# A change to a kernel

A Trainium2 kernel in raw Bass. Each change is traced through the code before it is run; then its result is given, and at the end why.

## The inputs

From the reference program:

~~~python
D_MODEL = 1024
BATCH = 1
SEQ = 512
DEPTH = 2
DEC_BATCH = 1
DEC_SEQ = 32
PAST_LEN = 256
CHUNK = 64
A_PAST_CHUNKS = 8
N_HEADS_A = 8
HEAD_DIM_A = 64
REL_MIN = -(CHUNK - 1)
REL_MAX = 2 * CHUNK
N_REL = REL_MAX - REL_MIN + 1
N_HEADS_B = 4
HEAD_K_B = 64
HEAD_V_B = 128
GATE_RANK = 16
GATE_NORM = 16.0
CONV_W = 31
D_FF = 4 * D_MODEL
N_AB_LAYERS = (DEPTH + 1) // 2
N_C_LAYERS = DEPTH // 2
EPS = 1e-6
WA = N_HEADS_A * HEAD_DIM_A
KB = N_HEADS_B * HEAD_K_B
VB = N_HEADS_B * HEAD_V_B
P_AB = 3 * WA + 2 * KB + 2 * VB + GATE_RANK
kernel_name = "chunk_band_gla_conformer_hybrid_step"
_drawn_inputs = setup_inputs
def setup_inputs(seed: int = 0) -> dict:
    key = jax.random.key(seed)
    ks = jax.random.split(key, 32)
    def nrm(k, shape, scale):
        return jax.random.normal(k, shape, jnp.float32) * scale
    la_len = min(A_PAST_CHUNKS * CHUNK, PAST_LEN)
    return {
        "x_prompt": nrm(ks[0], (BATCH, SEQ, D_MODEL), 1.0),
        "x_sample": nrm(ks[1], (DEC_BATCH, DEC_SEQ, D_MODEL), 1.0),
        "cache_a_k": nrm(ks[2], (N_AB_LAYERS, DEC_BATCH, la_len, N_HEADS_A, HEAD_DIM_A), 1.0),
        "cache_a_v": nrm(ks[3], (N_AB_LAYERS, DEC_BATCH, la_len, N_HEADS_A, HEAD_DIM_A), 1.0),
        "state_b": nrm(ks[4], (N_AB_LAYERS, DEC_BATCH, N_HEADS_B, HEAD_K_B, HEAD_V_B), 0.5),
        "cache_c": nrm(ks[5], (N_C_LAYERS, DEC_BATCH, CONV_W - 1, D_MODEL), 0.5),
        "norm_mix_g": 1.0 + nrm(ks[6], (DEPTH, D_MODEL), 0.02),
        "norm_ffn_g": 1.0 + nrm(ks[7], (DEPTH, D_MODEL), 0.02),
        "w_in_ab": nrm(ks[8], (N_AB_LAYERS, D_MODEL, P_AB), D_MODEL ** -0.5),
        "a_q_norm_g": 1.0 + nrm(ks[9], (N_AB_LAYERS, HEAD_DIM_A), 0.02),
        "a_k_norm_g": 1.0 + nrm(ks[10], (N_AB_LAYERS, HEAD_DIM_A), 0.02),
        "a_rel_bias": nrm(ks[11], (N_AB_LAYERS, N_HEADS_A, N_REL), 0.5),
        "b_gate_w_up": nrm(ks[12], (N_AB_LAYERS, GATE_RANK, KB), GATE_RANK ** -0.5),
        "b_gate_b": nrm(ks[13], (N_AB_LAYERS, KB), 0.1),
        "b_out_norm_g": 1.0 + nrm(ks[14], (N_AB_LAYERS, HEAD_V_B), 0.02),
        "w_out_ab": nrm(ks[15], (N_AB_LAYERS, D_MODEL, D_MODEL), D_MODEL ** -0.5),
        "c_w_pw1": nrm(ks[16], (N_C_LAYERS, D_MODEL, 2 * D_MODEL), D_MODEL ** -0.5),
        "c_b_pw1": nrm(ks[17], (N_C_LAYERS, 2 * D_MODEL), 0.02),
        "c_w_dw": nrm(ks[18], (N_C_LAYERS, CONV_W, D_MODEL), CONV_W ** -0.5),
        "c_b_dw": nrm(ks[19], (N_C_LAYERS, D_MODEL), 0.02),
        "c_ln_g": 1.0 + nrm(ks[20], (N_C_LAYERS, D_MODEL), 0.02),
        "c_ln_b": nrm(ks[21], (N_C_LAYERS, D_MODEL), 0.02),
        "c_w_pw2": nrm(ks[22], (N_C_LAYERS, D_MODEL, D_MODEL), D_MODEL ** -0.5),
        "c_b_pw2": nrm(ks[23], (N_C_LAYERS, D_MODEL), 0.02),
        "w_ffn_up": nrm(ks[24], (DEPTH, D_MODEL, D_FF), D_MODEL ** -0.5),
        "w_ffn_down": nrm(ks[25], (DEPTH, D_FF, D_MODEL), D_FF ** -0.5),
    }
def setup_inputs(seed=0):
    import zlib
    import numpy as np
    out = dict(_drawn_inputs(seed))
    spreads = {}
    factors = {'a_q_norm_g': 111.813,
     'b_out_norm_g': 16.531,
     'c_b_dw': 3.75,
     'c_ln_g': 141.157,
     'c_ln_b': 126.556,
     'c_b_pw2': 96.759,
     'norm_ffn_g': 5.043,
     'a_rel_bias': 4.889}
    for name, (base, spread) in spreads.items():
        noise = np.random.default_rng([zlib.crc32(name.encode()), seed]).standard_normal(out[name].shape)
        drawn = base * np.exp(spread * noise) if base else spread * noise
        out[name] = __import__('jax').numpy.asarray(drawn.astype(out[name].dtype))
    for name, factor in factors.items():
        out[name] = (out[name] * factor).astype(out[name].dtype)
    return out
~~~

## The kernel

This version passes the check below. Parts that the changes do not touch are left out, as marked.

~~~python
from contextlib import ExitStack
import concourse.bass as bass
from concourse import mybir
F32 = mybir.dt.float32
F32R = mybir.dt.float32r
ACT = mybir.ActivationFunctionType
ALU = mybir.AluOpType
AX = mybir.AxisListType
P = 128
D = 1024
KT = D // P
SEQ, DEC = 512, 32
TOK = SEQ + DEC
HALF = TOK // 2
TT = SEQ // P
NF = 4 * D // D
# ... lines 17 to 19 left out
PAST = 256
NREL = 192
RANK = 16
CONV = 31
PAD = CONV - 1
CW = SEQ + PAD + DEC + 2
# ... lines 26 to 29 left out
U_IN, U_OUT, U_FFN0 = 0, 12, 16
U_PW1 = U_FFN0 + 8 * NF
# ... lines 32 to 35 left out
X_MIX0, X_CAT, X_FFN0, X_MIX1, X_PW2, X_FFN1 = (8 * n for n in range(6))
V_MIX, V_FFN, V_B1, V_BDW, V_LNG, V_LNB, V_B2, V_GB, V_ON, V_QG, V_KG = 0, 16, 32, 48, 56, 64, 72, 80, 82, 83, 84
V_N = 85
T_Q, T_K, T_V, T_QB, T_KB, T_VB, T_GB = 0, 4, 8, 12, 14, 16, 20
N_PROJ = 24
def tile0(u):
    return 8 + 2 * u + (2 if u >= U_PW2 else 0)
def levels():
    return [64 >> n for n in range(7)]
def hybrid_kernel(nc, x_prompt, x_sample, cache_a_k, cache_a_v, state_b, cache_c, norm_mix_g, norm_ffn_g,
# ... lines 46 to 52 left out
    def sem(name):
        return ctx.enter_context(nc.semaphore(name))
    resid = sb(ctx, "resid", [P, KT, TOK])
# ... lines 56 to 70 left out
    vecs = sb(ctx, "vecs", [P, V_N])
# ... lines 72 to 81 left out
    sumsq = sb(ctx, "sumsq", [P, TOK])
    rstd = sb(ctx, "rstd", [P, CW])
    xn = sb(ctx, "xn", [P, 3, TOK])
    small = sb(ctx, "small", [P, 16])
    with ExitStack() as over:
        x_h = sb(over, "x_h", [P, KT, TOK], F32R)
        x_l = sb(over, "x_l", [P, KT, TOK], F32R)
        xf_h = sb(over, "xf_h", [P, KT, TOK], F32R)
        odd_h = sb(over, "odd_h", [P, KT, TOK], F32R)
        xf_l = sb(over, "xf_l", [P, KT, TOK], F32R)
# ... lines 92 to 107 left out
    with ExitStack() as over:
# ... lines 109 to 113 left out
        with ExitStack() as mix:
# ... lines 115 to 121 left out
            with ExitStack() as part:
                ck_rows = sb(part, "ck_rows", [P, 2, HA * DA])
                cv_rows = sb(part, "cv_rows", [P, 2, HA * DA])
                bias = sb(part, "bias", [P, 2, 512])
# ... lines 126 to 132 left out
        with ExitStack() as mix:
            glu = sb(mix, "glu", [P, KT, FW])
            cv = sb(mix, "cv", [P, KT, CW])
            sig = sb(mix, "sig", [P, 2, TOK])
# ... lines 137 to 141 left out
            ccn = sb(mix, "ccn", [PAD, 2, D])
        y_rows = sb(over, "y_rows", [P, 2, TT + 1, P])
        y_fin = sb(over, "y_fin", [P, 2, TOK])
    r_tok = xn[:, 0, :]
    gl_a, gl_b = xn[:, 0:2, :], xn[:, 2, :]
    lq, lone_q = (lq0, lq1), (sq[:, :, 0:TOK], lone_q1)
    ob_sqs = (sq[:, 0, 0:TOK], sq[:, 1, 0:TOK], xn[:, 1, :], xn[:, 2, :])
# ... lines 149 to 154 left out
    def slot(m):
        return ps[:, 2 * m:2 * m + 2, 0:HALF]
    def flat(m):
        return ps[:, 2 * m:2 * m + 2, :].rearrange("p a b -> p (a b)")
    def halves(ap):
        return ap.rearrange("p (a t) -> p a t", a=2)
    def sum_ps(n, w=HALF):
        return ps[:, 4 + 2 * n:6 + 2 * n, 0:w]
    def frames(c):
        return slice(c * P, c * P + (P if c < TT else DEC))
    def width(c):
        return P if c < TT else DEC
    x_landed = [sem(f"x_landed{c}") for c in range(TT + 1)]
    gains_landed, rows_landed = sem("gains_landed"), sem("rows_landed")
    late_landed = sem("late_landed")
    w_landed = [sem("w_landed0"), sem("w_landed1")]
    w_hi, w_lo = sem("w_hi"), sem("w_lo")
    consts = sem("consts")
    gains_T, gains_ready = sem("gains_T"), sem("gains_ready")
    r_ready = sem("r_ready")
    vec_T = sem("vec_T")
    vec_ready = sem("vec_ready")
    gemm_done = sem("gemm_done")
    slot_free = [sem("slot_free0"), sem("slot_free1")]
    sq_ready, sumsq_step, ms_ready, std_ready, rstd_ready = (sem(n) for n in (
        "sq_ready", "sumsq_step", "ms_ready", "std_ready", "rstd_ready"))
    xn_ready, xh_ready, xl_ready = sem("xn_ready"), sem("xh_ready"), sem("xl_ready")
    relu2_done, hidh_done, hidl_done = sem("relu2_done"), sem("hidh_done"), sem("hidl_done")
    wlr_hi, wlr_lo = sem("wlr_hi"), sem("wlr_lo")
    qk_sq_ready, qk_ms, qk_std, qk_norm = (sem(n) for n in ("qk_sq_ready", "qk_ms", "qk_std", "qk_norm"))
    rel_built, rel_stored, bias_landed, bias_ready = (sem(n) for n in (
        "rel_built", "rel_stored", "bias_landed", "bias_ready"))
    lr_done, lr_ready, gate_done, gate_abs, gate_min, gate_ln, bt_ready, eb_ready = (sem(n) for n in (
        "lr_done", "lr_ready", "gate_done", "gate_abs", "gate_min", "gate_ln", "bt_ready", "eb_ready"))
    rows_T = sem("rows_T")
    rows_out = [sem("rows_out_a"), sem("rows_out_v")]
    inverse_ready = sem("inverse_ready")
    silu_done, rows_made = sem("silu_done"), sem("rows_made")
    zeros_ready, lone_ready, lq1_ready, banks_zero, corners_ready = (sem(n) for n in (
        "zeros_ready", "lone_ready", "lq1_ready", "banks_zero", "corners_ready"))
    score_done, score_read, nmax_ready, exp_done, prob_ready, probT_done, probT_ready, o_done, o_copied = (
        sem(n) for n in ("score_done", "score_read", "nmax_ready", "exp_done", "prob_ready", "probT_done",
                         "probT_ready", "o_done", "o_copied"))
    lev_diff, lev_exp, lev_ready, kd_diff, kd_exp, kd_ready, kd_T, kd_rows_ready = (sem(n) for n in (
        "lev_diff", "lev_exp", "lev_ready", "kd_diff", "kd_exp", "kd_ready", "kd_T", "kd_rows_ready"))
    pairs_done, masked_done, pair_ready, kv_done, state_ready, ob_done, ob_ready = (sem(n) for n in (
        "pairs_done", "masked_done", "pair_ready", "kv_done", "state_ready", "ob_done", "ob_ready"))
    ob_sq, ob_gated, ob_ms, ob_std, ob_rstd, ob_spread, ob_cat = (sem(n) for n in (
        "ob_sq", "ob_gated", "ob_ms", "ob_std", "ob_rstd", "ob_spread", "ob_cat"))
    w_dw_hi, w_dw_lo, glu_hi, glu_lo, diag_ready, taps_done = (
        sem(n) for n in ("w_dw_hi", "w_dw_lo", "glu_hi", "glu_lo", "diag_ready", "taps_done"))
# ... lines 206 to 211 stand in the diff
    stored = sem("stored")
    def sum_flat(n):
        return ps[:, 4 + 2 * n:6 + 2 * n, :].rearrange("p a b -> p (a b)")
    def keys(n):
        return (n % 5 + 1) * P if n % 5 < TT else PAST + DEC
    def kd_bank(n):
        return 6 - 2 * n
# ... lines 219 to 231 left out
    def _(sp):
# ... lines 233 to 236 left out
        def load_parameters():
            for at, n, src in ((V_B1, 16, as_rows(c_b_pw1)), (V_BDW, 8, as_rows(c_b_dw)), (V_LNG, 8, as_rows(c_ln_g)),
                               (V_LNB, 8, as_rows(c_ln_b)), (V_B2, 8, as_rows(c_b_pw2)), (V_GB, 2, as_rows(b_gate_b)),
                               (V_ON, 1, b_out_norm_g)):
                sp.dma_start(vec_rows[at:at + n, :], src).then_inc(rows_landed, 16)
            for at, src in ((V_QG, a_q_norm_g), (V_KG, a_k_norm_g)):
                for b in range(2):
                    sp.dma_start(vec_rows[at:at + 1, b * DA:(b + 1) * DA], src).then_inc(rows_landed, 16)
# ... lines 245 to 250 left out
        def stream(u0, units, source, first=False):
            if first:
# ... lines 253 to 256 left out
            with sp.Fori(1 if first else 0, units // 2) as i:
                for s in range(2):
                    sp.wait_ge(w_lo, i * 2 + (u0 + s - 1))
                    sp.dma_start(w_raw[:, s], source(i * 2 + s)).then_inc(w_landed[s], 16)
        def columns(w, at=0):
            v = w_view(w)
            return lambda n: v[:, :, bass.ds(n * 256 + at, 256)]
        def ffn(layer, u0):
            for n, (way, c) in enumerate(FFN_ORDER):
                src = (columns(w_ffn_up[layer], c * D) if way == "up"
                       else columns(w_ffn_down[layer][c * D:(c + 1) * D, :]))
                stream(u0 + 4 * n, 4, src)
        stream(U_IN, 12, columns(w_in_ab[0]), first=True)
        sp.wait_ge(pairs_done, 10)
        stream(U_OUT, 4, columns(w_out_ab[0]))
        ffn(0, U_FFN0)
        stream(U_PW1, 8, columns(c_w_pw1[0]))
        stream(U_PW2, 4, columns(c_w_pw2[0]))
        ffn(1, U_FFN1)
# ... lines 276 to 284 left out
    def _(pool):
        steps = [0]
        def own(ins):
            ins.then_inc(p_step, 1)
            steps[0] += 1
            pool.wait_ge(p_step, steps[0])
# ... lines 291 to 297 left out
        own(pool.affine_select(out=ident[:], in_=ident[:], compare_op=ALU.not_equal, fill=1.0, base=0,
                               pattern=[[-1, P]], channel_multiplier=1))
# ... lines 300 to 313 left out
        def sum_squares(n, k, parity, first):
            pool.wait_ge(sq_ready, k + (8 * n + 1))
            if first:
                pool.tensor_copy(sumsq[:], sq[:, parity, 0:TOK]).then_inc(sumsq_step, 1)
            else:
                pool.wait_ge(sumsq_step, k + 8 * n)
                pool.tensor_tensor(sumsq[:], sumsq[:], sq[:, parity, 0:TOK], ALU.add).then_inc(sumsq_step, 1)
# ... lines 321 to 336 left out
        def load_bias(h):
            src = bass.AP(tensor=rel_dram.tensor, offset=h * P * 640 + P - 1, ap=[[640 - 1, P], [1, 512]])
            pool.dma_start(bias[:, h % 2, :], src).then_inc(bias_landed, 16)
            pool.wait_ge(bias_landed, 16 * (h + 1))
            pool.memset(bias[0:CHUNK, h % 2, 512 - CHUNK:512], NEG).then_inc(bias_ready, 1)
# ... lines 342 to 374 left out
        pool.wait_ge(gemm_done, tile0(U_PW1))
        pool.memset(glu[:, :, 0:PAD], 0.0).then_inc(glu_edges, 1)
        pool.tensor_copy(glu[:, :, PAD + SEQ:PAD + SEQ + PAD], cc_T[:]).then_inc(glu_edges, 1)
        pool.memset(glu[:, :, FW - 2:FW], 0.0).then_inc(glu_edges, 1)
        pool.wait_ge(slot_free[0], tile0(U_PW2) // 2)
        pool.wait_ge(slot_free[1], tile0(U_PW2) // 2)
# ... lines 381 to 385 left out
    def _(act):
        steps = [0]
        def own(ins):
            ins.then_inc(a_step, 1)
            steps[0] += 1
            act.wait_ge(a_step, steps[0])
        for at, src in ((V_MIX, norm_mix_g), (V_FFN, norm_ffn_g)):
            act.dma_start(vec_rows[at:at + 16, :], as_rows(src)).then_inc(gains_landed, 16)
        def split_hi(u, i, d):
            s = d % 2
            act.wait_ge(w_landed[s], i * 16 + 16 * (u // 2 + d // 2 + 1))
            if not (u == 0 and isinstance(i, int) and i == 0 and d < 2):
                act.wait_ge(gemm_done, i * 2 * 2 + (tile0(u + d - 2) + 2))
            act.activation(w_h[s][:], w_raw[:, s], ACT.Copy).then_inc(w_hi, 1)
        def phase(u0, units, evacuate, first=None):
            if first:
                for s in range(2):
                    split_hi(u0, 0, s + 1)
                    if s == 0:
                        first()
                    evacuate(0, s)
            with act.Fori(1 if first else 0, units // 2) as i:
                for s in range(2):
                    split_hi(u0, i, s + 1)
                    evacuate(i, s)
        def square(n, k, parity, ready, at):
            act.wait_ge(ready, at)
# ... lines 413 to 415 left out
        def resid_tile(k):
            return resid[:, k, :] if isinstance(k, int) else \
                resid[:, bass.ds(k, 1), :].rearrange("p o t -> p (o t)")
        def hi_gain(x0, xh, k, gain, ready, at):
            act.wait_ge(ready, at)
            act.activation(xh[:, k, :] if isinstance(k, int) else
                           xh[:, bass.ds(k, 1), :].rearrange("p o t -> p (o t)"), resid_tile(k), ACT.Copy,
                           scale=vecs[:, bass.ds(k + gain, 1)]).then_inc(xh_ready, 1)
        def frame_std(n):
            act.wait_ge(ms_ready, n + 1)
            act.activation(halves(sumsq[:]), sum_ps(0), ACT.Sqrt, bias=eps[:, 0:1]).then_inc(std_ready, 1)
        act.wait_ge(consts, 1)
        act.wait_ge(gains_ready, 1)
        for k in range(KT):
            hi_gain(0, x_h, k, V_MIX, slot_free[k % 2], k // 2 + 1)
            if k == 3:
                split_hi(0, 0, 0)
            square(0, k, k % 2, slot_free[k % 2], k // 2 + 1)
# ... lines 434 to 444 stand in the diff
                act.wait_ge(slot_free[m], i * 2 + (tile0(s) // 2 + 1))
                act.activation(qk_sq[:, bass.ds(t, 1), :], proj[:, bass.ds(t, 1), :], ACT.Square)\
                    .then_inc(qk_sq_ready, 1)
        def std_qk(i, s):
            act.wait_ge(qk_ms, i * 2 + (s + 1))
            act.wait_ge(qk_norm, i * 2 + (s + 2))
            act.activation(halves(sumsq[:]), sum_ps(s), ACT.Sqrt, bias=eps[:, 0:1]).then_inc(qk_std, 1)
        phase(0, 4, squares_qk, first=lambda: frame_std(0))
        phase(4, 6, std_qk)
# ... lines 454 to 456 left out
        for g in range(0, 17, 2):
            act.wait_ge(rows_T, g + 1)
            dst, src = rows_group(g)
            act.activation(dst, src, ACT.Copy).then_inc(rows_out[0], 1)
        def exp_scores(n):
# ... lines 462 to 464 left out
            act.activation(p, p, ACT.Exp, bias=small[0:M, 4 + b:5 + b], accum_out=small[0:M, 8 + b:9 + b])\
                .then_inc(exp_done, 1)
        def copy_probT(n):
# ... lines 468 to 472 left out
            ins = act.activation(prob_T[:, n % 2, 0:full], ps[:, 2 + n % 2, 0:full], ACT.Copy)
            if nk % P:
                ins = act.activation(prob_T[0:nk % P, n % 2, full:full + M], ps[0:nk % P, 2 + n % 2, full:full + M],
                                     ACT.Copy)
            ins.then_inc(probT_ready, 1)
        def copy_o(n):
# ... lines 479 to 481 left out
            act.activation(proj[b:b + DA, T_Q + h // 2, frames(c)], ps[b:b + DA, 4 + n % 2, 0:width(c)],
                           ACT.Copy).then_inc(o_copied, 1)
        def copy_lone_q(n):
            act.wait_ge(zeros_ready, 2 * (n + 1))
            for b in range(2):
                rows = slice(b * DKB, (b + 1) * DKB)
                ins = act.activation(lone_q[n][rows, b, :], proj[rows, T_QB + n, :], ACT.Copy)
            ins.then_inc(lone_ready, 1)
        def exp_decays(n):
            if n < 2:
                act.wait_ge(gate_done, n + 1)
                own(act.activation(halves(gl_a[:, n, :]), sum_ps(n), ACT.Abs, bias=vecs[:, V_GB + n:V_GB + n + 1]))
                act.activation(gl_a[:, n, :], gl_a[:, n, :], ACT.Exp, scale=-1.0).then_inc(gate_abs, 1)
            if n == 2:
                act.wait_ge(gate_abs, 2)
                act.activation(gl_a, gl_a, ACT.Ln, bias=1.0).then_inc(gate_ln, 1)
# ... lines 498 to 505 left out
            if 9 <= n < 23 and n % 2 == 1:
                l = (n - 9) // 2
                cols = slice(0, SEQ if l < 2 else TOK)
# ... lines 509 to 518 left out
        for n in range(2):
            act.wait_ge(kd_T, n + 1)
            src = kd_bank(n)
            act.activation(kd_rows[:, 0:TT, n * P:(n + 1) * P], ps[:, src, :].rearrange("p (c f) -> p c f", f=P),
                           ACT.Copy)
            act.activation(kd_rows[0:DEC, TT, n * P:(n + 1) * P], ps[0:DEC, src + 1, 0:P], ACT.Copy)\
# ... lines 525 to 529 left out
        def corners(d):
# ... lines 531 to 534 left out
            for n, w in enumerate(levels()[:3]):
                for j in range(0, M - w, 2 * w):
                    src = ps[j:j + w, n // 2, n % 2 * 256:n % 2 * 256 + 256].rearrange("p (b i) -> p b i", b=2)
                    ins = act.activation(masked[j:j + w, 6 * (d % 2), :, j + w:j + 2 * w], src[:, :, j + w:j + 2 * w],
                                         ACT.Copy, scale=DKB ** -0.5)
# ... lines 540 to 542 left out
        for m in range(20):
# ... lines 544 to 547 left out
            act.activation(proj[:, T_VB + h, frames(c)], ps[:, 4 + m % 2, 0:width(c)], ACT.Copy)\
# ... lines 549 to 558 left out
        for k in range(KT):
# ... lines 560 to 563 left out
            if k == 4:
                act.wait_ge(ob_ms, 1)
                act.activation(halves(rstd[:, 0:TOK]), sum_ps(0), ACT.Sqrt, bias=eps[:, 0:1])\
                    .then_inc(ob_std, 1)
            if k < 4:
                src = proj[:, T_Q + k, :]
            else:
# ... lines 571 to 583 stand in the diff
            base = 4 * 8 * layer + 8 * c
            def evacuate(i, s):
                for m in range(2):
                    act.wait_ge(slot_free[m], i * 2 + (tile0(u0 + s) // 2 + 1))
                    act.activation(relu2[:, m, :], relu[:, m, :], ACT.Square).then_inc(relu2_done, 1)
                    act.wait_ge(relu2_done, i * 4 + (base + 2 * s + m + 1))
                    act.activation(hid_h[c % 2][:, bass.ds(i * 4 + (2 * s + m), 1), :].rearrange("p o t -> p (o t)"),
                                   relu2[:, m, :], ACT.Copy).then_inc(hidh_done, 1)
            return evacuate
        def ffn(layer, u0, last):
            for n, (way, c) in enumerate(FFN_ORDER):
                u = u0 + 4 * n
                if way == "up":
                    phase(u, 4, hidden(layer, c, u), first=(lambda: frame_std(2 * layer + 1)) if c == 0 else None)
                elif c < NF - 1:
# ... lines 599 to 613 stand in the diff
            m = i * 2 + s
            for t in range(PE_TAPS):
                for part, w in ((diag_h, w_dw_h[:].bitcast(F32)), (diag_l, w_dw_l[:])):
                    w = w.rearrange("p k c -> p (k c)")
                    ins = act.activation(part[:, s, t, :], ident[:], ACT.Identity,
                                         scale=w[:, bass.ds(m * PE_TAPS + t, 1)])
            ins.then_inc(diag_ready, 1)
# ... lines 621 to 626 stand in the diff
                split_hi(U_PW1, i, s + 2)
                diagonals(i, s)
        gate(KT // 2 - 1, 0)
        split_hi(U_PW1, KT // 2 - 1, 2)
        diagonals(KT // 2 - 1, 0)
        act.wait_ge(taps_done, KT)
        diagonals(KT // 2 - 1, 1)
        gate(KT // 2 - 1, 1)
        act.wait_ge(taps_done, KT + 2)
        act.wait_ge(gemm_done, tile0(U_PW2) - 1)
        act.activation(ccn[:, 0, :], flat(0)[0:PAD, :], ACT.Copy).then_inc(slot_free[0], 1)
# ... lines 638 to 643 left out
        act.activation(rstd[:].rearrange("p (a t) -> p a t", a=2), sum_ps(1, CW // 2), ACT.Sqrt,
                       bias=eps[:, 0:1]).then_inc(cv_std, 1)
        for k in range(KT):
            act.wait_ge(cv_norm, k + 1)
            if k >= 3:
                act.wait_ge(xl_ready, X_PW2 + k - 2)
            for to, of in ((slice(0, SEQ), slice(0, SEQ)), (slice(SEQ, TOK), slice(SEQ + PAD, SEQ + PAD + DEC))):
                ins = act.activation(xn[:, k % 3, to], cv[:, k, of], ACT.Silu, scale=vecs[:, V_LNG + k:V_LNG + k + 1],
                                     bias=vecs[:, V_LNB + k:V_LNB + k + 1])
            ins.then_inc(cv_silu, 1)
            act.wait_ge(cv_silu, k + 1)
            act.activation(x_h[:, k, :], xn[:, k % 3, :], ACT.Copy).then_inc(xh_ready, 1)
        act.wait_ge(stored, 16 * 8)
        phase(U_PW2, 4, squares_of(3, U_PW2, V_FFN + 8))
        def y_out(u):
            for i in range(2):
                for s in range(2):
                    if u + 2 * i + s + 1 < U_END:
                        split_hi(u, i, s + 1)
                    for m in range(2):
# ... lines 664 to 668 left out
                        act.activation(y_rows[:, k % 2, 0:TT, :], b[:, 0:SEQ].rearrange("p (c f) -> p c f", f=P),
                                       ACT.Copy).then_inc(y_stage, 1)
                        act.activation(y_rows[0:DEC, k % 2, TT, :], b[0:DEC, 512:512 + P], ACT.Copy)\
                            .then_inc(y_stage, 1)
        ffn(1, U_FFN1, y_out)
    @block.tensor
    def _(pe):
        pe.wait_ge(gains_landed, 32)
        pe.wait_ge(consts, 1)
        pe.transpose(ps[:, 4, 0:V_B1], vec_rows[0:V_B1, :], ident[0:V_B1, 0:V_B1]).then_inc(gains_T, 1)
        for k in range(KT):
            if k >= 2:
                pe.wait_ge(slot_free[k % 2], k // 2)
# ... lines 682 to 687 left out
            ins.then_inc(gemm_done, 1)
# ... lines 689 to 693 left out
        for k in range(KT):
            ins = pe.transpose(ps[:, 6, k * PAD:(k + 1) * PAD], cc_rows[:, k * P:(k + 1) * P], ident[0:PAD, 0:PAD])
        ins.then_inc(vec_T, 1)
        def keep_clock(n, bank):
            any_bits = ones[:].bitcast(mybir.dt.bfloat16)
            for _ in range(n):
                pe.matmul(ps[:, bank, 0:2 * P], any_bits[:, 0:P], any_bits, start=True, stop=True)
# ... lines 701 to 704 left out
        def norm(n):
            pe.wait_ge(sumsq_step, 8 * (n + 1))
            mean_of(sum_ps(0), sumsq, mean_d).then_inc(ms_ready, 1)
        def tile(s, m, xh, xl, ready=None):
# ... lines 709 to 716 left out
            ins.then_inc(gemm_done, 1)
        def unit(u0, i, s, xh, xl, ready=None, between=None):
            pe.wait_ge(w_lo, i * 2 + (u0 + s + 1))
            for m in range(2):
                pe.wait_ge(slot_free[m], i * 2 + tile0(u0 + s) // 2)
# ... lines 722 to 724 left out
        def project(u0, units, xh, xl, x0=None, before=lambda i, s: None, after=lambda i, s: None, between=None):
            ready = None if x0 is None else (lambda k: pe.wait_ge(xl_ready, x0 + k + 1))
# ... lines 727 to 738 left out
        project(0, 4, x_h, x_l, X_MIX0, between=mean_square)
# ... lines 740 to 744 left out
        project(4, 8, x_h, x_l, before=qk_mean)
# ... lines 746 to 753 left out
        pe.wait_ge(slot_free[0], tile0(U_OUT) // 2)
        pe.wait_ge(slot_free[1], tile0(U_OUT) // 2)
# ... lines 756 to 876 left out
        keep_clock(8, 0)
# ... lines 878 to 888 left out
        keep_clock(36, 0)
        pe.wait_ge(ob_rstd, 1)
        for h in range(HB):
            if h >= 2:
                pe.wait_ge(ob_cat, h - 1)
            mean_of(sum_ps(1 - h % 2), rstd, pick_row[:, h, :]).then_inc(ob_spread, 1)
        project(U_OUT, 4, x_h, x_l, X_CAT)
        def ffn(layer, u0, x0, last):
            for n, (way, c) in enumerate(FFN_ORDER):
                u = u0 + 4 * n
                if way == "up":
                    if c == 0:
                        project(u, 4, xf_h, xf_l, x0, between=lambda: norm(2 * layer + 1))
                    else:
                        project(u, 4, xf_h, xf_l)
                    continue
                pe.wait_ge(hidl_done, 2 + 32 * layer + 8 * (c + 1))
                if c < NF - 1:
                    project(u, 4, hid_h[c % 2], hid_l[c % 2])
# ... lines 908 to 916 stand in the diff
            for m in range(2):
# ... lines 918 to 923 stand in the diff
            pe.wait_ge(glu_lo, m + 1)
            pe.wait_ge(conv_ready, m + 1)
            for t in range(PE_TAPS):
                for q, (a, b) in enumerate(((diag_h, glu_h), (diag_h, glu_l), (diag_l, glu_h))):
                    for c in range(2):
                        at = t + c * (CW // 2)
                        ins = pe.matmul(sum_ps(1, CW // 2)[:, c, :], a[:, s, t, :], b[:, s, at:at + CW // 2],
                                        start=(t == 0 and q == 0), stop=(t == PE_TAPS - 1 and q == 2))
            ins.then_inc(taps_done, 1)
        def add_mean(i, d, start=False, stop=False):
            pe.wait_ge(conv_ready, i * 2 + (d + 2))
            src = cv[:, bass.ds(i * 2 + d, 1), :].rearrange("p o t -> p (o t)")
# ... lines 936 to 944 left out
                gated(i, s + 1)
                add_taps(i, s)
                add_mean(i, s - 1)
        gated(KT // 2 - 1, 1)
        add_taps(KT // 2 - 1, 0)
        add_mean(KT // 2 - 1, -1)
        for n in range(2):
# ... lines 952 to 957 stand in the diff
        add_taps(KT // 2 - 1, 1)
        add_mean(KT // 2 - 1, 0)
        add_mean(KT // 2 - 1, 1, stop=True).then_inc(cvmean, 1)
        pe.wait_ge(slot_free[0], tile0(U_PW2) // 2)
        for k in range(KT):
            keep_clock(8 if k == 0 else 2, 0)
            pe.wait_ge(cv_sq, k + 1)
            mean_of(sum_ps(1, CW // 2), sq[:, k % 2, :], mean_d, CW // 2, k == 0, k == KT - 1).then_inc(cv_var, 1)
        keep_clock(70, 0)
        project(U_PW2, 4, x_h, x_l, X_PW2)
        def last_down(u, h, l):
# ... lines 969 to 976 left out
            for i in range(2):
                for s in range(2):
                    pe.wait_ge(w_lo, u + 2 * i + s + 1)
                    for m in range(2):
                        k = 4 * i + 2 * s + m
                        pe.wait_ge(slot_free[m], tile0(u + 2 * i + s) // 2)
# ... lines 983 to 986 left out
        ffn(1, U_FFN1, X_FFN1, last_down)
    @block.vector
    def _(dve):
        steps = [0]
        def own(ins):
            ins.then_inc(v_step, 1)
            steps[0] += 1
            dve.wait_ge(v_step, steps[0])
# ... lines 995 to 999 left out
        dve.tensor_copy(vecs[:, 0:V_B1], ps[:, 4, 0:V_B1]).then_inc(gains_ready, 1)
# ... lines 1001 to 1005 left out
        def phase(u0, units, evacuate, first=None):
            if first:
                for s in range(2):
                    split_lo(u0, 0, s + 1)
                    if s == 0:
                        first()
                    evacuate(0, s)
            with dve.Fori(1 if first else 0, units // 2) as i:
                for s in range(2):
                    split_lo(u0, i, s + 1)
                    evacuate(i, s)
        def lo_gain(k, x0, xl, xh, gain):
            dve.wait_ge(xh_ready, k + (x0 + 1))
            r, l, h = at(resid, k), at(xl, k), at(xh, k).bitcast(F32)
            dve.scalar_tensor_tensor(out=l, in0=r, scalar=vecs[:, bass.ds(k + gain, 1)], in1=h,
                                     op0=ALU.mult, op1=ALU.subtract).then_inc(xl_ready, 1)
# ... lines 1022 to 1043 stand in the diff
            if k < KT:
                dve.wait_ge(gemm_done, k + 1)
                dve.tensor_copy(resid[:, k, :], flat(k % 2)[:, 0:TOK]).then_inc(slot_free[k % 2], 1)
            if k == 5:
                split_lo(0, 0, 0)
            if k:
                dve.wait_ge(slot_free[(k - 1) % 2], (k + 1) // 2)
                lo_gain(k - 1, X_MIX0, x_l, x_h, V_MIX)
        dve.wait_ge(vec_T, 1)
        own(dve.tensor_copy(vecs[:, V_B1:V_N], ps[:, 7, V_B1:V_N]))
        for k in range(4):
            dve.tensor_scalar(g_qk[:, k:k + 1], vecs[:, V_QG:V_QG + 1], DA ** -0.5, None, ALU.mult)
            dve.tensor_copy(g_qk[:, 4 + k:5 + k], vecs[:, V_KG:V_KG + 1])
# ... lines 1057 to 1059 left out
        dve.tensor_copy(cc_T[:].rearrange("p k c -> p (k c)"), ps[:, 6, 0:KT * PAD]).then_inc(vec_ready, 1)
# ... lines 1061 to 1070 left out
        def scaled(i, s, u0):
            for m in range(2):
                dve.wait_ge(gemm_done, i * 4 + (tile0(u0 + s) + m + 1))
                dve.tensor_tensor(halves(at(proj, i * 4 + (2 * (u0 + s) + m))), slot(m), halves(r_tok), ALU.mult)\
                    .then_inc(slot_free[m], 1)
        def evac_rest(i, s):
# ... lines 1077 to 1079 left out
            dve.reciprocal(rstd[:, 0:TOK], sumsq[:]).then_inc(rstd_ready, 1)
            dve.wait_ge(rstd_ready, t + 1)
            dve.scalar_tensor_tensor(out=at(proj, t), in0=at(proj, t), scalar=g_qk[:, bass.ds(t, 1)],
                                     in1=rstd[:, 0:TOK], op0=ALU.mult, op1=ALU.mult).then_inc(qk_norm, 1)
        phase(0, 4, lambda i, s: scaled(i, s, 0), first=lambda: frame_scale(0))
        phase(4, 6, evac_rest)
# ... lines 1086 to 1090 left out
        dve.tensor_tensor(halves(lr[:]), ps[0:RANK, 4:6, 0:HALF], halves(r_tok)[0:RANK], ALU.mult)\
# ... lines 1092 to 1096 left out
        def biased(n):
            h, c = n // 5, n % 5
            M, nk = width(c), keys(n)
            first = 512 - nk if c < TT else 384 - PAST
# ... lines 1101 to 1106 left out
            dve.tensor_tensor_reduce(prob[0:M, b, 0:nk], ps[0:M, n % 2, 0:nk], bias[0:M, h % 2, first:first + nk],
                                     1.0, -3.0e38, ALU.add, ALU.max, small[0:M, b:b + 1]).then_inc(score_read, 1)
        def negated_max(n):
            M, b = width(n % 5), n % 4
            dve.wait_ge(score_read, n + 1)
            dve.tensor_scalar(small[0:M, 4 + b:5 + b], small[0:M, b:b + 1], -1.0, None, ALU.mult)\
                .then_inc(nmax_ready, 1)
        def inverse_sum(n):
            M, b = width(n % 5), n % 4
            dve.wait_ge(exp_done, n + 1)
            dve.reciprocal(small[0:M, 12 + b:13 + b], small[0:M, 8 + b:9 + b]).then_inc(inverse_ready, 1)
        def normalised(n):
            M, nk, b = width(n % 5), keys(n), n % 4
            dve.wait_ge(inverse_ready, n + 1)
            dve.tensor_scalar(prob[0:M, b, 0:nk], prob[0:M, b, 0:nk], small[0:M, 12 + b:13 + b], None, ALU.mult)\
# ... lines 1122 to 1135 left out
        def prepare_gla(n):
            if 3 <= n < 5:
# ... lines 1138 to 1143 left out
                for c in range(TT + 1):
                    dve.tensor_tensor_scan(bt[:, g, frames(c)], ones[:, 0:width(c)], gl_b[:, frames(c)], 0.0,
                                           ALU.mult, ALU.add).then_inc(bt_ready, 1)
# ... lines 1147 to 1163 left out
            if 21 <= n < 23:
# ... lines 1165 to 1167 left out
                dve.scalar_tensor_tensor(out=qe[:, n - 21, :], in0=proj[:, T_QB + n - 21, :], scalar=DKB ** -0.5,
                                         in1=eb[:, n - 21, :], op0=ALU.mult, op1=ALU.mult).then_inc(kd_ready, 1)
# ... lines 1170 to 1191 left out
        def mask_pairs(d):
# ... lines 1193 to 1196 left out
            for half in (1, 0):
                ls = slice(3, 4) if half == 0 else slice(4, 8)
# ... lines 1199 to 1202 left out
                for b in range(2):
                    ins = dve.tensor_tensor(masked[0:M, ls.start - 2:ls.stop - 2, b, 0:M], src[:, :, b, :],
                                            masks[0:M, ls.start - 3:ls.stop - 3, 0:M], ALU.mult)
                ins.then_inc(masked_done, 1)
        def sum_levels(d):
# ... lines 1208 to 1212 left out
            first = d % 2
            dve.tensor_reduce(pair[0:M, d % 2, :, 0:M],
                              masked[0:M, first:first + 6, :, 0:M].rearrange("p l b i -> p b i l"),
                              AX.X, ALU.add).then_inc(pair_ready, 1)
        def new_state(m):
# ... lines 1218 to 1224 left out
            else:
                last = frames(c).stop - 1
                dve.scalar_tensor_tensor(out=st, in0=st, scalar=eb[b:b + DKB, h // 2, last:last + 1], in1=kv,
                                         op0=ALU.mult, op1=ALU.add).then_inc(state_ready, 1)
        def gated_ob(h):
# ... lines 1230 to 1232 left out
            dve.scalar_tensor_tensor(out=o, in0=o, scalar=vecs[:, V_ON:V_ON + 1], in1=proj[:, T_GB + h, :],
                                     op0=ALU.mult, op1=ALU.mult).then_inc(ob_gated, 1)
# ... lines 1235 to 1255 left out
        for k in range(4):
            lo(k, X_CAT, proj[:, T_Q + k, :])
        dve.wait_ge(ob_std, 1)
        dve.reciprocal(rstd[:, 0:TOK], rstd[:, 0:TOK]).then_inc(ob_rstd, 1)
        dve.wait_ge(ob_gated, HB)
        for h in range(HB + 1):
            if h < HB:
                dve.wait_ge(ob_spread, h + 1)
                o = halves(proj[:, T_VB + h, :])
# ... lines 1265 to 1271 stand in the diff
                    dve.wait_ge(gemm_done, i * 4 + (tile0(u0 + s) + m + 1))
                    r = halves(at(resid, k))
                    if bias_at is None:
                        dve.tensor_tensor(r, slot(m), r, ALU.add).then_inc(slot_free[m], 1)
                    else:
                        dve.scalar_tensor_tensor(out=r, in0=slot(m), scalar=vecs[:, bass.ds(k + bias_at, 1)], in1=r,
# ... lines 1278 to 1284 stand in the diff
            def evacuate(i, s):
                for m in range(2):
                    t = i * 4 + (2 * s + m)
                    dve.wait_ge(gemm_done, i * 4 + (tile0(u0 + s) + m + 1))
                    dve.wait_ge(hidl_done, t + base + 1)
                    dve.scalar_tensor_tensor(out=halves(relu[:, m, :]), in0=slot(m), scalar=0.0, in1=halves(r_tok),
                                             op0=ALU.max, op1=ALU.mult).then_inc(slot_free[m], 1)
                    dve.wait_ge(hidh_done, t + (base + 1))
                    dve.tensor_tensor(at(hid_l[c % 2], t), relu2[:, m, :], at(hid_h[c % 2], t).bitcast(F32),
                                      ALU.subtract).then_inc(hidl_done, 1)
            return evacuate
        def ffn(layer, u0, last):
            for n, (way, c) in enumerate(FFN_ORDER):
                u = u0 + 4 * n
                if way == "up":
                    phase(u, 4, hidden(layer, c, u), first=(lambda: frame_scale(2 * layer + 1)) if c == 0 else None)
                elif c < NF - 1:
                    phase(u, 4, add_resid(u))
# ... lines 1303 to 1325 stand in the diff
            for n, t in enumerate(taps):
                if n == 8 and not (isinstance(m, int) and m == KT - 1):
                    split_lo(U_PW1, i, s + 2)
                to = (y, odd)[n % 2]
                tap = w[:, bass.ds(m * CONV + t, 1)]
                src = u[:, t:t + CW]
                if n == 0:
                    ins = dve.tensor_scalar(y, src, tap, vecs[:, bass.ds(m + V_BDW, 1)], ALU.mult, ALU.add)
                elif n == 1:
                    dve.wait_ge(conv_ready, m + 1)
                    ins = dve.tensor_scalar(odd, src, tap, None, ALU.mult)
# ... lines 1337 to 1341 left out
                else:
                    dve.wait_ge(conv_step, m * (len(taps) + 1) + (n - 1))
                    ins = dve.scalar_tensor_tensor(out=to, in0=src, scalar=tap, in1=to, op0=ALU.mult, op1=ALU.add)
                ins.then_inc(conv_step, 1)
            dve.wait_ge(taps_done, m + 3)
            dve.wait_ge(conv_step, m * (len(taps) + 1) + len(taps))
            yh = y.rearrange("p (a t) -> p a t", a=2)
            dve.tensor_tensor(yh, sum_ps(1, CW // 2), yh, ALU.add).then_inc(conv_step, 1)
# ... lines 1350 to 1355 stand in the diff
        glu_conv(KT // 2 - 1, 0)
        glu_conv(KT // 2 - 1, 1)
        dve.wait_ge(cvmean, 1)
        for k in range(KT):
            y = cv[:, k, :].rearrange("p (a t) -> p a t", a=2)
            dve.scalar_tensor_tensor(out=y, in0=sum_ps(0, CW // 2), scalar=-1.0, in1=y, op0=ALU.mult, op1=ALU.add)\
                .then_inc(cv_centred, 1)
        dve.wait_ge(gemm_done, tile0(U_PW2))
        dve.tensor_copy(ccn[:, 1, :], flat(1)[0:PAD, :]).then_inc(slot_free[1], 1)
        dve.wait_ge(cv_std, 1)
        own(dve.reciprocal(rstd[:], rstd[:]))
        for k in range(KT + 1):
            if k < KT:
                dve.tensor_tensor(cv[:, k, :], cv[:, k, :], rstd[:], ALU.mult).then_inc(cv_norm, 1)
            if k >= 1:
                lo(k - 1, X_PW2, xn[:, (k - 1) % 3, :])
        dve.wait_ge(stored, 16 * 8)
        phase(U_PW2, 4, add_resid(U_PW2, V_B2, X_FFN1, V_FFN + 8))
        def y_out(u):
            for i in range(2):
                for s in range(2):
                    if u + 2 * i + s + 1 < U_END:
                        split_lo(u, i, s + 1)
                    for m in range(2):
                        k = 4 * i + 2 * s + m
                        dve.wait_ge(gemm_done, tile0(u + 2 * i + s) + m + 1)
                        if k >= 2:
                            dve.wait_ge(y_T, k - 1)
                        dve.tensor_tensor(halves(y_fin[:, k % 2, :]), slot(m), halves(resid[:, k, :]), ALU.add)\
                            .then_inc(y_ready, 1)
                        dve.wait_ge(y_ready, k + 1)
                        dve.engine_nop().then_inc(slot_free[m], 1)
        ffn(1, U_FFN1, y_out)
# ... lines 1389 to 1416 left out
~~~

## The check

Each version is built for the chip and then run in the instruction-level simulator with its race detector on. The run must end, and the outputs must be finite and agree with the reference within bounds. A version can fail by a data race, a semaphore race, a deadlock, NaN or inf, wrong values, a read of memory that it has not written, or a refusal by the build. The simulator fills memory that was never written with NaN and refuses most reads of bytes that still belong to an earlier tile.

## Change 1, to the kernel above

~~~diff
--- before.py
+++ after.py
@@ -206,6 +206,7 @@
     glu_edges, conv_step, conv_ready, cvmean, cv_centred, cv_sq, cv_var, cv_std, cv_norm, cv_silu = (
         sem(n) for n in ("glu_edges", "conv_step", "conv_ready", "cvmean", "cv_centred", "cv_sq",
                          "cv_var", "cv_std", "cv_norm", "cv_silu"))
+    sig_ready, u_ready = sem("sig_ready"), sem("u_ready")
     y_ready, y_T, y_stage = sem("y_ready"), sem("y_T"), sem("y_stage")
     y_stored = [sem("y_stored0"), sem("y_stored1")]
     a_step, v_step, p_step = sem("a_step"), sem("v_step"), sem("p_step")
@@ -434,11 +435,6 @@
         act.wait_ge(vec_ready, 1)
         act.activation(w_dw_h[:], w_dw[:, :, 0:PE_TAPS], ACT.Copy).then_inc(w_dw_hi, 1)
         act.activation(wlr_h[:, :, 0:RANK], wlr[:], ACT.Copy).then_inc(wlr_hi, 1)
-        def norm(n, x0):
-            frame_std(n)
-            for k in range(KT):
-                act.wait_ge(xn_ready, k + 1)
-                act.activation(x_h[:, k, :], xn[:, k % 3, :], ACT.Copy).then_inc(xh_ready, 1)
         def squares_qk(i, s):
             for m in range(2):
                 t = i * 4 + (2 * s + m)
@@ -571,13 +567,13 @@
                 act.wait_ge(ob_cat, k - 3)
                 src = proj[:, T_VB + k - 4, :]
             act.activation(x_h[:, k, :], src, ACT.Copy).then_inc(xh_ready, 1)
-        def squares_of(n, u0, gain=None):
+        def squares_of(n, u0, gain=None, xh=xf_h):
             def evacuate(i, s):
                 for m in range(2):
                     k, at = i * 4 + (2 * s + m), i * 2 + (tile0(u0 + s) // 2 + 1)
                     square(n, k, m, slot_free[m], at)
                     if gain is not None:
-                        hi_gain(n, xf_h, k, gain, slot_free[m], at)
+                        hi_gain(n, xh, k, gain, slot_free[m], at)
             return evacuate
         phase(U_OUT, 4, squares_of(1, U_OUT, V_FFN))
         def hidden(layer, c, u0):
@@ -599,15 +595,14 @@
                     phase(u, 4, lambda i, s: None)
                 else:
                     last(u)
-        ffn(0, U_FFN0, lambda u: phase(u, 4, squares_of(2, u)))
-        norm(2, X_MIX1)
+        ffn(0, U_FFN0, lambda u: phase(u, 4, squares_of(2, u, V_MIX + 8, x_h)))
         def gate(i, s):
             m = i * 2 + s
-            act.wait_ge(gemm_done, i * 4 + (tile0(U_PW1 + s) + 1))
-            act.activation(halves(sig[:, s, :]), slot(0), ACT.Sigmoid,
-                           bias=vecs[:, bass.ds(i * 2 + (V_B1 + 8 + s), 1)]).then_inc(slot_free[0], 1)
+            act.wait_ge(slot_free[0], m + (tile0(U_PW1) // 2 + 1))
+            act.activation(sig[:, s, :], sig[:, s, :], ACT.Sigmoid,
+                           bias=vecs[:, bass.ds(i * 2 + (V_B1 + 8 + s), 1)]).then_inc(sig_ready, 1)
             act.wait_ge(taps_done, m + 1)
-            act.wait_ge(slot_free[1], m + (tile0(U_PW1) // 2 + 1))
+            act.wait_ge(u_ready, m + 1)
             act.activation(glu_h[:, s, :], glu[:, bass.ds(m, 1), :].rearrange("p o t -> p (o t)"), ACT.Copy)\
                 .then_inc(glu_hi, 1)
         def diagonals(i, s):
@@ -621,6 +616,7 @@
         act.wait_ge(w_dw_lo, 1)
         act.wait_ge(glu_edges, 3)
         split_hi(U_PW1, 0, 1)
+        frame_std(2)
         with act.Fori(0, KT // 2 - 1) as i:
             for s in range(2):
                 gate(i, s)
@@ -908,9 +904,6 @@
                 else:
                     last(u, hid_h[c % 2], hid_l[c % 2])
         ffn(0, U_FFN0, X_FFN0, lambda u, h, l: project(u, 4, h, l))
-        keep_clock(28, 6)
-        norm(2)
-        keep_clock(60, 6)
         def gated(i, d):
             s = d % 2
             pe.wait_ge(w_lo, i * 2 + (U_PW1 + d + 1))
@@ -918,6 +911,8 @@
                 pe.wait_ge(slot_free[m], i * 2 + tile0(U_PW1 + d) // 2)
                 first = isinstance(i, int) and i + d + m == 0
                 tile(s, m, x_h, x_l, (lambda k: pe.wait_ge(xl_ready, X_MIX1 + k + 1)) if first else None)
+                if first:
+                    norm(2)
         def add_taps(i, d):
             m, s = i * 2 + d, d % 2
             pe.wait_ge(diag_ready, m + 1)
@@ -952,6 +947,7 @@
             pe.wait_ge(slot_free[n], tile0(U_PW2) // 2 - 1)
         for n in range(2):
             at = SEQ if n == 0 else SEQ + PAD + DEC
+            pe.wait_ge(u_ready, KT)
             for k in range(KT):
                 ins = pe.transpose(flat(n)[0:PAD, k * P:(k + 1) * P], glu[:, k, at:at + PAD], ident[:])
             ins.then_inc(gemm_done, 1)
@@ -1022,22 +1018,10 @@
         def frame_scale(n):
             dve.wait_ge(std_ready, n + 1)
             dve.reciprocal(r_tok, sumsq[:]).then_inc(r_ready, 1)
-            dve.wait_ge(r_ready, (n + 3) // 2)
+            dve.wait_ge(r_ready, n + 1)
         def lo(k, x0, src):
             dve.wait_ge(xh_ready, x0 + k + 1)
             dve.tensor_tensor(x_l[:, k, :], src, x_h[:, k, :].bitcast(F32), ALU.subtract).then_inc(xl_ready, 1)
-        def norm(n, x0, gain):
-            dve.wait_ge(std_ready, n + 1)
-            own(dve.reciprocal(rstd[:, 0:TOK], sumsq[:]))
-            for k in range(KT + 1):
-                if k < KT:
-                    if k >= 3:
-                        dve.wait_ge(xl_ready, x0 + k - 2)
-                    dve.scalar_tensor_tensor(out=xn[:, k % 3, :], in0=resid[:, k, :],
-                                             scalar=vecs[:, gain + k:gain + k + 1], in1=rstd[:, 0:TOK],
-                                             op0=ALU.mult, op1=ALU.mult).then_inc(xn_ready, 1)
-                if k >= 1:
-                    lo(k - 1, x0, xn[:, (k - 1) % 3, :])
         def at(tensor, t):
             return tensor[:, t, :] if isinstance(t, int) else tensor[:, bass.ds(t, 1), :].rearrange("p o t -> p (o t)")
         for k in range(KT + 1):
@@ -1265,7 +1249,7 @@
                 dve.tensor_tensor(o, sum_ps(1 - h % 2), o, ALU.mult).then_inc(ob_cat, 1)
             if h >= 1:
                 lo(h + 3, X_CAT, proj[:, T_VB + h - 1, :])
-        def add_resid(u0, bias_at=None, x0=None, gain=None):
+        def add_resid(u0, bias_at=None, x0=None, gain=None, xl=xf_l, xh=xf_h):
             def evacuate(i, s):
                 for m in range(2):
                     k = i * 4 + (2 * s + m)
@@ -1278,7 +1262,7 @@
                                                  op0=ALU.add, op1=ALU.add).then_inc(slot_free[m], 1)
                 if gain is not None:
                     for m in range(2):
-                        lo_gain(i * 4 + (2 * s + m), x0, xf_l, xf_h, gain)
+                        lo_gain(i * 4 + (2 * s + m), x0, xl, xh, gain)
             return evacuate
         def hidden(layer, c, u0):
             base = 32 * layer + 8 * c
@@ -1303,23 +1287,29 @@
                 else:
                     last(u)
         phase(U_OUT, 4, add_resid(U_OUT, None, X_FFN0, V_FFN))
-        ffn(0, U_FFN0, lambda u: phase(u, 4, add_resid(u)))
-        norm(2, X_MIX1, V_MIX + 8)
+        ffn(0, U_FFN0, lambda u: phase(u, 4, add_resid(u, None, X_MIX1, V_MIX + 8, x_l, x_h)))
         dve.wait_ge(glu_edges, 3)
         def glu_conv(i, s):
             m = i * 2 + s
-            dve.wait_ge(slot_free[0], m + (tile0(U_PW1) // 2 + 1))
+            dve.wait_ge(gemm_done, i * 4 + (tile0(U_PW1 + s) + 1))
+            dve.tensor_tensor(halves(sig[:, s, :]), slot(0), halves(r_tok), ALU.mult).then_inc(slot_free[0], 1)
             dve.wait_ge(gemm_done, i * 4 + (tile0(U_PW1 + s) + 2))
             u = at(glu, m)
             for to, ps_part, frames_ in ((PAD, ps[:, 2, 0:HALF], slice(0, HALF)),
                                          (PAD + HALF, ps[:, 3, 0:SEQ - HALF], slice(HALF, SEQ)),
                                          (2 * PAD + SEQ, ps[:, 3, SEQ - HALF:HALF], slice(SEQ, TOK))):
                 n = frames_.stop - frames_.start
-                ins = dve.scalar_tensor_tensor(out=u[:, to:to + n], in0=ps_part,
+                ins = dve.tensor_tensor(u[:, to:to + n], ps_part, r_tok[:, frames_], ALU.mult)
+            ins.then_inc(slot_free[1], 1)
+            dve.wait_ge(slot_free[1], m + (tile0(U_PW1) // 2 + 1))
+            dve.wait_ge(sig_ready, m + 1)
+            for to, frames_ in ((PAD, slice(0, SEQ)), (2 * PAD + SEQ, slice(SEQ, TOK))):
+                n = frames_.stop - frames_.start
+                ins = dve.scalar_tensor_tensor(out=u[:, to:to + n], in0=u[:, to:to + n],
                                                scalar=vecs[:, bass.ds(m + V_B1, 1)], in1=sig[:, s, frames_],
                                                op0=ALU.add, op1=ALU.mult)
-            ins.then_inc(slot_free[1], 1)
-            dve.wait_ge(slot_free[1], m + (tile0(U_PW1) // 2 + 1))
+            ins.then_inc(u_ready, 1)
+            dve.wait_ge(u_ready, m + 1)
             y, odd = at(cv, m), rstd[:]
             w = w_dw[:].rearrange("p k c -> p (k c)")
             taps = range(PE_TAPS, CONV)
@@ -1350,6 +1340,7 @@
             dve.wait_ge(conv_step, m * (len(taps) + 1) + (len(taps) + 1))
             dve.tensor_tensor(y, y, odd, ALU.add).then_inc(conv_ready, 1)
         split_lo(U_PW1, 0, 1)
+        frame_scale(2)
         with dve.Fori(0, KT // 2 - 1) as i:
             for s in range(2):
                 glu_conv(i, s)
~~~

### Trace

**Step 1, inventory.**
- New semaphores `sig_ready` and `u_ready`.
- ACT `norm` removed: a wait on `xn_ready`, a copy to `x_h`, `xh_ready` +1 eight times.
- ACT `squares_of` gains `xh`. The last down phase of layer 0 now runs `hi_gain` into `x_h`.
- ACT `gate` now runs Sigmoid in place on `sig`, with `slot_free[0]`, `sig_ready` and `u_ready`.
- ACT `frame_std(2)` is placed after `split_hi(U_PW1, 0, 1)`.
- PE: two `keep_clock` calls on bank 6 and the standalone `norm(2)` go. `norm(2)` (banks 4, 5) now follows the first PW1 tile. The transposes also wait on `u_ready`.
- DVE: the `r_ready` target becomes `n + 1` and `norm` is removed. `add_resid` gains `xl`, `xh`. `glu_conv` scales both PSUM slots by `r_tok`. `frame_scale(2)` is added.

**Step 2, arithmetic.** Previously x was resid·gain·rstd. Now `hi_gain` and `lo_gain` form resid·gain in two parts, and the product is scaled per token by `r_tok`. A per-token factor commutes with the contraction over channels. The gate becomes sigmoid(r·g + b) and the value r·v + b, with bias added after scaling in both. The gain column is `k + V_MIX + 8`, so 8..15, the columns the removed `norm` used.

**Step 3, can `x_h` be overwritten while the last down phase still reads it?** That phase has c = NF-1 = 3 and reads `hid_h[1]`, `hid_l[1]`. Their definitions are left out; a tensor named `odd_h` is printed beside `x_h`. If even chunks live in `x_h`, their last matmuls belong to an earlier unit. `hi_gain` waits `slot_free[m]`, which DVE raises only after `gemm_done` of a last-phase tile, and the Trainium skill (TensorE) says MATMULs complete in program order. Nothing printed puts chunk 3 in `x_h`.

**Step 4, counts of `xh_ready` and `xl_ready`.** X_MIX1 = 24. The eight `hi_gain` calls raise `xh_ready` from 24 to 32, and `lo_gain` waits `k + 25`: 25 for k=0, 29 for k=4, 32 for k=7. PE's first tile waits `xl_ready` 25..32. The removed `norm` pair supplied the same eight of each, so X_PW2 = 32 still holds. `lo_gain` reads `resid` that DVE wrote; its `xh_ready` wait follows ACT's `slot_free` wait, so that write is complete.

**Step 5, statistics chain.** PE issues tile (0,0), gemm 105, then `norm(2)` waits `sumsq_step` 24, writes banks 4 and 5 and gives `ms_ready` 3. ACT waits 3, overwrites `sumsq`, and raises `std_ready` to 3. DVE waits 3, writes `r_tok`, and waits `r_ready` 3. Calls are n = 0, 1, 2, 3, each adding one, so targets 1, 2, 3, 4 match; the old formula skipped n=2. Does `add_mean` hit banks 4, 5 too early? Its `conv_ready` wait for channel tile 0 comes after DVE's `frame_scale(2)`, hence after ACT's read. Pool rewrites `sumsq` only for n=3, whose `sq_ready` follows DVE evacuations made after the reciprocal.

**Step 6, does startup deadlock?** `tile0(U_PW1)` = 8 + 2·48 = 104. Pool raises `glu_edges` after gemm 104, reached without PW1. ACT then splits unit 49 (needs gemm tile0(47)+2 = 104), and DVE splits its low part. PE tile (0,0) needs `w_lo` 49, given in the preceding phase by `split_lo(..., s + 1)` at its last trip, and `slot_free[0]` 52 from the last FFN evacuation. Neither depends on `frame_scale(2)`.

**Step 7, first trip m=0.** DVE waits gemm 105, writes `sig[:,0]`, and `slot_free[0]` becomes 53. ACT waits 53 and applies Sigmoid; `sig_ready` is 1. DVE waits gemm 106, writes the three scaled pieces, raises `slot_free[1]` to 53, waits 53 and `sig_ready` 1, then rewrites the pieces and gives `u_ready` 1. ACT's `glu_h` copy waits `u_ready` 1. The Sigmoid precedes ACT's `taps_done` and `u_ready` waits, so no circle forms.

**Step 8, slices.** HALF = 272. Piece lengths are 272, 240 and 32, with `r_tok` at 0:272, 272:512 and 512:544. The second pass covers 30:542 with `sig` 0:512 and 572:604 with 512:544. The cached edge 542:572 stays untouched. Each scaling `tensor_tensor` has one PSUM input, which VectorE allows.

**Step 9, middle trip m=3 and buffer reuse.** `sig[:,1]` was last read by DVE at m=1, and `u_ready` 2 was waited for. ACT's Sigmoid at m=1 was waited for through `sig_ready` 2. PE unit 4 needs both slots at tile0(52)//2 = 56, given by DVE at m=3. DVE's `split_lo` at tap 8 needs ACT's split after `gate(3)`, which needs `u_ready` 4, already given. The loop advances.

**Step 10, tail m=6, 7.** ACT: `gate(6)`, a split waiting gemm 118 (unit 6 complete), `diagonals(6)`, `taps_done` 8 (channel tile 5, by the `m + 3` rule), `diagonals(7)`, `gate(7)`. DVE completes m=6 with `taps_done` 9; PE issues `add_taps(6)` before its slot waits. DVE then raises both slots to 60; PE waits 60 and `u_ready` 8. That needs `sig_ready` 8, whose `gate(7)` requires only slot 60. The old slot wait no longer proves `glu` final, and `pe.wait_ge(u_ready, KT)` restores that order. The ccn copies then make 61, matching tile0(56)//2 = 61, ordered by gemm 121 and 122.

**Step 11, does `r_tok` survive?** It is `xn[:, 0, :]`. The printed writers are the reciprocals and the Silu, which waits `cv_norm` 1, after DVE's last `glu_conv`. The left-out `gl_a` use is in the earlier mixer. `rstd`, the odd-tap accumulator, holds nothing needed now.

**Step 12, removed waits.** `own` in `norm` counted `v_step` through `steps`, so later counts stay consistent. `xn_ready` has no printed waiter left. The initial offsets of `taps_done` and `conv_ready` are in left-out lines. `keep_clock` raises no printed semaphore. The printed semaphores number below the 256 on the core, of which some are reserved, so two more likely fit.

**Step 13, weighing.** No fault was found. The riskiest new access is the early write of `x_h` and `x_l` during the last down phase, ordered by `hi_gain(n, xh, k, gain, slot_free[m], at)` behind in-order matmuls. The remaining doubt is the left-out aliasing of the `hid` buffers and of the mixer space. The forecast is that the version will pass.

Verdict before the run: it passes the check (chance of passing: 87 in 100).

### Result

The version passed the check. It also gave the right result on a Trainium2 chip.

## Why change 1 passed

A near version failed with a data race:

~~~text
RaceCondition: Single-core race (core 0)
WRITE(glu) without proper synchronization with prior op READ(glu) which is PE instruction #6516, but this WRITE is only synchronized with PE instructions through #6506.
Prior Instruction I-7974 :  PE Matmult out=[dt.float32@ps_set+896:[[4096, 30], [1, 128]]] in=[dt.float32@ident_set:[[128, 128], [1, 128]], dt.float32@glu_set+4754:[[4848, 128], [1, 30]]] start_tensor_calc=True stop_tensor_calc=True is_transpose=True tile_size=(128, 32) tile_position=(0, 0)  update:S[gemm_done]++1
[cut]
~~~

From that version to this one:

~~~diff
--- before.py
+++ after.py
@@ -948,4 +948,5 @@
         for n in range(2):
             at = SEQ if n == 0 else SEQ + PAD + DEC
+            pe.wait_ge(u_ready, KT)
             for k in range(KT):
                 ins = pe.transpose(flat(n)[0:PAD, k * P:(k + 1) * P], glu[:, k, at:at + PAD], ident[:])
~~~

The place most easily broken is the pair of tail transposes that read `glu`. The PE waits for both slots at `tile0(U_PW2) // 2 - 1` = 60. `slot_free[1]` is now raised by the `r_tok` scaling. The bias-and-sigmoid `scalar_tensor_tensor` then rewrites `glu` in place and raises `u_ready`, so slot 60 no longer means that `glu` is final. `pe.wait_ge(u_ready, KT)` waits for all eight channel tiles.

The near version lacks that line. Its message names a transpose reading `glu_set+4754` with row 4848 = 8 × 606. Since 4754 = 7 × 606 + 512, this is k = 7 with `at = SEQ`, columns 512:542; the output offset 896 = 7 × 128 agrees. The printed part of the message does not name the instruction of the unordered WRITE. The code leaves the in-place `scalar_tensor_tensor` of m = 7 over columns 30:542, because the earlier scaling write of that tile is covered by the slot wait and the printed edge writes do not touch columns 512:542.

The rule comes from the message and the code: a read of `glu` and a later write of it on another engine need a wait between them. Before the change, the final write itself raised `slot_free[1]`, and that protected the transposes.

The trace in hindsight. The forecast was right. Step 10 decided it: "The old slot wait no longer proves `glu` final", closed by the `u_ready` wait.

Step 10's "requires only slot 60" holds for the wait of the Sigmoid itself: ahead of `gate(7)` ACT also passes `act.wait_ge(taps_done, KT)`, which is 8 and which the step lists.

Step 11 is false in "The printed writers are the reciprocals and the Silu" and "left-out `gl_a` use": the printed Abs, Exp and Ln activations also write `gl_a`, whose first plane is `xn[:, 0, :]`. They come in the earlier mixer, so the conclusion stands.

Step 3 rested on the left-out `hid` definitions, step 5 on left-out Pool calls, step 6 on left-out `split_lo`, and step 12 on left-out initial offsets. The pass settles these doubts for this build and run.

To carry over. When a change splits one write into an early write that frees a PSUM slot and a later in-place rewrite, check every reader of the SBUF result that relied on the slot semaphore and see that it now waits for the last write.
